# Transformer block with gated mixing, dilated attention and product-key experts

A Trainium2 kernel in raw Bass, and a series of changes to it. Each change is traced through the code, then its result is given.

Four engine programs and a DMA program on the sync queue run side by side and are ordered only by counting semaphores. Five token tiles, the last one with 32 sample tokens, pass through a norm, the input projections, a gated mixing stage, attention and the output projection. An expert phase of 34 steps follows. For each step Pool gathers sixteen rows per partition of `u_tab` and of `v_tab` into rings of eight and four slots, DVE forms the products in `hid`, ACT applies the Gelu and builds a scaled `diag`, and PE accumulates into `acc`. During the steps of one tile, `route` chooses the experts of the next one from the results of `queries` and `key_scores`, and `route_link` counts the links inside each route.

## The inputs

The reference program's inputs, by name, type and shape:

~~~text
x_prompt: float32 [1, 512, 1024]
x_sample: float32 [8, 4, 1024]
cache_k_win: float32 [1, 8, 1024, 12, 64]
cache_v_win: float32 [1, 8, 1024, 12, 64]
attn_norm: float32 [1, 1024]
w_in: float32 [1, 1024, 2816]
ln_v_g: float32 [1, 256]
ln_v_b: float32 [1, 256]
w_s: float32 [1, 4, 128, 128]
b_s: float32 [1, 4, 128]
w_out: float32 [1, 1024, 1024]
ffn_norm: float32 [1, 1024]
peer_w_q: float32 [1, 1024, 2048]
peer_sub_keys: float32 [1, 8, 2, 128, 128]
peer_u: float32 [1, 16384, 1024]
peer_v: float32 [1, 16384, 1024]
final_norm: float32 [1024]
~~~

## The kernel

This version passes the check below. Parts that the changes do not touch are left out, as marked.

~~~python
import math
from contextlib import ExitStack
import numpy as np
import concourse.bass as bass
from concourse import mybir
from concourse.alu_op_type import AluOpType as ALU
ACT = mybir.ActivationFunctionType
AX = mybir.AxisListType
F32 = mybir.dt.float32
U32 = mybir.dt.uint32
P = 128
D = 1024
KD = D // P
SEQ = 512
NB, NS = 8, 4
NSAMP = NB * NS
PAST = 1024
DA, DB, NH, HD = 256, 768, 12, 64
GA = 4
PAIRS = NH // 2
TOK = SEQ + NSAMP
TILES = [(t * P, P) for t in range(SEQ // P)] + [(SEQ, NSAMP)]
NT = len(TILES)
SAMP = NT - 1
HALF = DB // 2
CHUNKS = [("uv", 0, 2 * DA)] + [(n, 2 * DA + i * DB + j * HALF, HALF)
                                for i, n in enumerate("qkv") for j in range(2)]
BRANCHES = ((128, 1), (512, 4), (2048, 16))
NEG = -1e30
EPS = 1e-6
STRIDED = 128
NEAR = 512
CK = STRIDED + NEAR
NEWK = NSAMP
SROWS = NH * NS
SCOLS = CK + NEWK
HEADS = 8
NKEYS = 128
TOPK = 16
SLOTS = HEADS * TOPK
UR, VR = 8, 4
GROUPS = P // NSAMP
LINKS = 13
STEPS = [HEADS] * (NT - 1) + [HEADS // GROUPS]
FIRST = [sum(STEPS[:t]) for t in range(NT)]
NSTEP = sum(STEPS)
def build(nc, x_p, x_s, k_cache, v_cache, gains, w_in, ln_gb, w_sT, b_sT, w_out, w_q, keysT, u_tab, v_tab,
# ... lines 48 to 50 left out
    with ctx:
        def sb(name, n, dt=F32):
            return ctx.enter_context(nc.sbuf_tensor(name, [P, n], dt))
        def sem(name):
            return ctx.enter_context(nc.semaphore(name))
# ... lines 56 to 61 left out
        def cut(area, a, *dims):
            n = math.prod(dims)
            v = area[:, a:a + n]
            if len(dims) == 2:
                v = v.rearrange("p (a b) -> p a b", a=dims[0])
            if len(dims) == 3:
                v = v.rearrange("p (a b c) -> p a b c", a=dims[0], b=dims[1])
            return v
        W_SLOTS = 4
# ... lines 71 to 86 left out
        QB = 344
        q_blk = [cut(area_x, 3 * SCOLS + 1024 + s * QB, QB) for s in range(2)]
        def blocks_of(q, r0, c0):
            w = SROWS + 2 * NS
            v = q[r0:r0 + HD, 0:PAIRS * w + 2 * NS]
            return v[:, c0:c0 + PAIRS * w].rearrange("p (r w) -> p r w", w=w)[:, :, 0:NS]
# ... lines 93 to 104 left out
        w_s32 = sb("w_s32", GA * NS)
        w_sb = sb("w_sb", GA * NSAMP)
        bs = sb("bs", 2 * GA)
        tril = sb("tril", P)
        blockm = sb("blockm", NSAMP)
        rope = sb("rope", NT * 32)
        rope_ab = sb("rope_ab", 4 * 96)
        iota = sb("iota", TOPK)
        small = sb("small", 24)
        eps = sb("eps", 1)
        lnst = sb("lnst", NT * 8)
        att = sb("att", 3 * 8)
        eid = sb("eid", NSTEP * TOPK, U32)
        gate = sb("gate", NSTEP * TOPK)
        u_idx = sb("u_idx", UR, U32)
        v_idx = sb("v_idx", VR, U32)
        hid = sb("hid", TOPK)
        gelu = sb("gelu", TOPK)
        wts = sb("wts", TOPK)
        ident4 = sb("ident4", NSAMP)
        diag = [cut(area_c, s * P, P) for s in range(VR)]
        q_row = cut(area_c, 512, 2 * P)
        q_col = cut(area_c, 768, 2, P)
        s_cur = cut(area_v, NT * D, 2, NKEYS)
        s_left = cut(area_v, NT * D + 256, 2, NKEYS)
        cand = cut(area_c, 1024, TOPK * TOPK)
        cand_left = cut(area_c, 1280, TOPK * TOPK)
        hot = [cut(area_v, NT * D + 512 + c * 256, TOPK, TOPK) for c in range(2)]
        tops = cut(area_c, 1536, HEADS, TOPK)
        eid_samp = cut(area_c, 1664, SLOTS)
        gate_samp = cut(area_c, 1792, SLOTS)
        rt = cut(area_c, 1920, 9 * TOPK)
        rtu = sb("rtu", 5 * TOPK, U32)
        val = [rt[:, c * TOPK:(c + 1) * TOPK] for c in range(2)]
        idf = [rt[:, (2 + c) * TOPK:(3 + c) * TOPK] for c in range(2)]
# ... lines 140 to 147 left out
        bank = [ctx.enter_context(nc.psum_tensor(f"bank{i}", [P, 2, 512], F32)) for i in range(4)]
        def half(i):
            return bank[i // 2][:, i % 2, :]
        def wide(i, n):
            return bank[i].rearrange("p a b -> p (a b)")[:, 0:n]
# ... lines 153 to 173 left out
        out_done, x2_ready, squared2, xn_ready = sem("out_done"), sem("x2_ready"), sem("squared2"), sem("xn_ready")
        xn_turned, xnT_ready = sem("xn_turned"), sem("xnT_ready")
        qz = sem("qz")
        q_done, q_copied, q_turned, qT_copied = sem("q_done"), sem("q_copied"), sem("q_turned"), sem("qT_copied")
        s_done, s_ready = sem("s_done"), sem("s_ready")
        tops_exped = sem("tops_exped")
        u_landed = [sem(f"u_landed{s}") for s in range(UR)]
        v_landed = [sem(f"v_landed{s}") for s in range(VR)]
        u_free, v_free = sem("u_free"), sem("v_free")
        staged = sem("staged")
        gelu_done, w_ready, diag_ready = sem("gelu_done"), sem("w_ready"), sem("diag_ready")
        passed = sem("passed")
        eid_ready, eid_samp_ready = sem("eid_ready"), sem("eid_samp_ready")
        route_link = sem("route_link")
        acc_read, y_squared, y_ready = sem("acc_read"), sem("y_squared"), sem("y_ready")
        block = ctx.enter_context(nc.Block())
        N_CONST = 1 + 1 + NT + 1 + 2 * NB + 7 + GROUPS
        UNITS = [(c, t) for c in range(len(CHUNKS)) for t in range(NT)]
        QK = [(c, t) for c, t in UNITS if CHUNKS[c][0] in "qk"]
        qk_at = {u: i for i, u in enumerate(QK)}
        N_QKV = len(UNITS) - NT
        ATT = [(h, t) for h in range(NH) for t in range(NT - 1)] + [("s", b) for b in range(NB)]
        N_PROMPT = NH * (NT - 1)
        NOUT = 2 * 2 * NT
        MIXED = NT
        def span(u):
            return (P, (u[1] + 1) * P) if u[0] != "s" else (SROWS, SCOLS)
        def wait_apart(engine, what, value):
            engine.wait_ge(what, value)
            engine.sem_inc(passed, 1)
        def peer_x(t):
            return NSAMP if t == SAMP else P
        @block.sync
        def _(sp):
            for t, (a, n) in enumerate(TILES):
                src = x_p[a:a + n, :] if t < SAMP else x_s
                sp.dma_start(x[0:n, t, :], src).then_inc(x_in[t], 16)
                if t == 0:
                    sp.dma_start(gain[:], gains[0:1, :].broadcast_to([P, D])).then_inc(gain_in, 16)
                    sp.dma_start(ident[:], ident_c).then_inc(consts_in, 16)
            def load_w(c):
                s = c % W_SLOTS
                _, a, n = CHUNKS[c]
                sp.dma_start(w_ring[s][:, :, 0:n],
                             w_in[:, a:a + n].rearrange("(k p) n -> p k n", p=P)).then_inc(w_in_sem[s], 16)
            load_w(0)
            sp.dma_start(lngb, ln_gb.rearrange("(o a) d -> o a d", o=1).broadcast_to([P, 2, DA])).then_inc(consts_in, 16)
            for t, (a, n) in enumerate(TILES):
                sp.dma_start(rope[0:n, 32 * t:32 * t + 32], rope_c[a:a + n, :]).then_inc(consts_in, 16)
            load_w(1)
            sp.dma_start(w_s[:].rearrange("p (g i) -> p g i", g=GA), w_sT.rearrange("g j i -> j g i")).then_inc(consts_in, 16)
            for b in range(NB):
                sp.dma_start(w_s32[b * NS:(b + 1) * NS, :].rearrange("p (g i) -> p g i", g=GA),
                             w_sT[:, 0:NS, 0:NS].rearrange("g j i -> j g i")).then_inc(consts_in, 16)
                sp.dma_start(bs[b * NS:(b + 1) * NS, GA:2 * GA], b_sT[0:NS, :]).then_inc(consts_in, 16)
            sp.dma_start(bs[:, 0:GA], b_sT).then_inc(consts_in, 16)
            sp.dma_start(tril[:], tril_c).then_inc(consts_in, 16)
            sp.dma_start(blockm[0:NSAMP, :], blockm_c).then_inc(consts_in, 16)
            sp.dma_start(iota[:], iota_c).then_inc(consts_in, 16)
            sp.dma_start(logc, logc_c).then_inc(consts_in, 16)
            sp.dma_start(smask[0:SROWS, :], smask_c).then_inc(consts_in, 16)
            sp.dma_start(snew[0:SROWS], snew_c).then_inc(consts_in, 16)
            for g in range(GROUPS):
                sp.dma_start(ident4[g * NSAMP:(g + 1) * NSAMP, :], ident_c[0:NSAMP, 0:NSAMP]).then_inc(consts_in, 16)
            load_w(2)
            load_w(3)
# ... lines 240 to 245 left out
            for c, t in QK:
                if CHUNKS[c][0] == "k":
# ... lines 248 to 250 left out
                    j = CHUNKS[c][1] - 2 * DA - DB
                    sp.dma_start(dst[a:a + n, j:j + HALF], k_stage[i - 2 * NT][0:n, :]).then_inc(kv_out, 16)
            sp.wait_ge(qkv_read, N_QKV)
            for t, (a, n) in enumerate(TILES):
                dst, a = (v_p, a) if t < SAMP else (v_s, 0)
                sp.dma_start(dst[a:a + n, :], v_tok[0:n, t, :]).then_inc(kv_out, 16)
            sp.dma_start(gv_s, vn[0:NSAMP, SAMP, :]).then_inc(kv_out, 16)
            sp.wait_ge(proj_done, len(UNITS))
            for b in range(NB):
# ... lines 260 to 275 left out
            for t, (a, n) in enumerate(TILES):
                sp.wait_ge(y_ready, t + 1)
                dst = y_p[a:a + n, :] if t < SAMP else y_s
                sp.dma_start(dst, x[0:n, t, :]).then_inc(y_out, 16)
            sp.wait_ge(y_out, 16 * NT)
            sp.wait_ge(kv_out, 16 * (2 * NT + NT + 1))
        @block.tensor
        def _(pe):
            pe.wait_ge(consts_in, 16 * N_CONST)
            def turn(out, src, n):
                return pe.transpose(out, src, ident[0:n, 0:n])
# ... lines 287 to 294 left out
            def turn_qk(i):
                c, t = QK[i]
                n = TILES[t][1]
                pe.wait_ge(roped, i + 1)
                if i >= 2:
                    pe.wait_ge(qkT_ready, i - 1)
                else:
                    pe.wait_ge(hT_ready, NT)
                src = q_stage[i % 3] if CHUNKS[c][0] == "q" else k_stage[i - 2 * NT]
                for j in range(3):
                    mm = turn(half(4 + i % 2)[:, j * P:j * P + n], src[0:n, j * P:(j + 1) * P], n)
                mm.then_inc(qk_turned, 1)
# ... lines 307 to 325 left out
            def gmlp(t):
                n = TILES[t][1]
                if t >= 2:
                    pe.wait_ge(gated, t - 1)
                for g in range(GA):
                    lhs = w_s[:, g * P:(g + 1) * P] if t < SAMP else w_sb[0:n, g * NSAMP:(g + 1) * NSAMP]
                    mm = pe.matmul(half(4 + t % 2)[0:n, g * HD:(g + 1) * HD], lhs, vn[0:n, t, g * HD:(g + 1) * HD],
                                   start=True, stop=True)
                mm.then_inc(mixed_done, 1)
            def turn_gated(t):
                n = TILES[t][1]
                pe.wait_ge(gated, t + 1)
                if t >= 2:
                    pe.wait_ge(gT_ready, t - 1)
                for k in range(2):
                    mm = turn(half(6 + t % 2)[:, k * P:k * P + n], u_tok[0:n, t, k * P:(k + 1) * P], n)
                mm.then_inc(g_turned, 1)
# ... lines 343 to 369 left out
            def turn_probs(u):
                r, n = span(ATT[u])
                pe.wait_ge(normed, u + 1)
                if u >= 2:
                    pe.wait_ge(pT_ready, u - 1)
                for j, a in enumerate(range(0, n, P)):
                    w = min(P, n - a)
                    mm = turn(half(4 + u % 2)[0:w, j * r:(j + 1) * r], score[u % 3][0:r, a:a + w], r)
                mm.then_inc(p_turned, 1)
# ... lines 379 to 408 left out
            def turn_xn(t):
                a, n = TILES[t]
                pe.wait_ge(xn_ready, t + 1)
                if t >= 2:
                    pe.wait_ge(xnT_ready, t - 1)
                for k in range(KD):
                    mm = turn(bank[2 + t % 2][:, k // 4, (k % 4) * P:(k % 4) * P + n], xn[0:n, t, k * P:(k + 1) * P], n)
                mm.then_inc(xn_turned, 1)
# ... lines 417 to 424 left out
                    for c in range(2):
                        for k in range(KD):
                            mm = pe.matmul(bank[t % 2][0:n, c, :], featT[:, k, a:a + n], w_o[:, k, c * 512:(c + 1) * 512],
                                           start=(k == 0), stop=(k == KD - 1))
                    mm.then_inc(out_done, 1)
                if t >= 1:
                    turn_xn(t - 1)
            def queries(t, h, n_done):
                a, n = TILES[t]
                pe.wait_ge(q_copied, n_done)
                for k in range(KD):
                    mm = pe.matmul(ps_q[0:n, 0:2 * P], featT[:, k, a:a + n], wq[:, k, bass.ds(h * 2 * P, 2 * P)],
                                   start=(k == 0), stop=(k == KD - 1))
                mm.then_inc(q_done, 1)
            def turn_queries(t, n_done):
                n = TILES[t][1]
                wait_apart(pe, q_copied, n_done + 1)
                for c in range(2):
                    mm = turn(ps_qT[:, c * P:c * P + n], q_row[0:n, c * P:(c + 1) * P], n)
                mm.then_inc(q_turned, 1)
            def key_scores(t, h, n_done):
                n = TILES[t][1]
                pe.wait_ge(qT_copied, n_done + 1)
                pe.wait_ge(s_ready, n_done)
                for c in range(2):
                    mm = pe.matmul(ps_s[0:n, c * NKEYS:(c + 1) * NKEYS], q_col[:, c, 0:n],
                                   keys[:, bass.ds((2 * h + c) * NKEYS, NKEYS)], start=True, stop=True)
                mm.then_inc(s_done, 1)
            def slot(t, g, j):
                n = peer_x(t)
                s = j % VR
                pe.wait_ge(diag_ready, g * TOPK + j + 1)
                pe.wait_ge(v_landed[s], (g * (TOPK // VR) + j // VR + 1) * 16)
                for c in range(2):
                    mm = pe.matmul(acc[0:n, c, :], diag[s][:, 0:n], v_ring[s][:, c * 512:(c + 1) * 512],
                                   start=False, stop=False, skip_group_check=True)
                mm.then_inc(v_free, 1)
            def step(t, g, nxt):
                for j in range(TOPK):
                    slot(t, g, j)
                    if nxt and j == 3:
                        queries(nxt[0], nxt[1], nxt[2])
                    if nxt and j == 7:
                        turn_queries(nxt[0], nxt[2])
                    if nxt and j == 11:
                        key_scores(nxt[0], nxt[1], nxt[2])
# ... lines 471 to 477 left out
            for t in range(NT):
# ... lines 479 to 486 left out
                if t == 0:
                    mm.then_inc(v_free, VR)
                last = STEPS[t] - 1
                with pe.Fori(0, last) as i:
# ... lines 491 to 493 left out
        def _(act):
            def copy(out, src, scale=1.0):
                return nc.scalar.activation(out, src, ACT.Copy, scale=scale)
            ssq, rms = small[:, 0:8], small[:, 8:16]
            def root(t, summed, k, done):
                n = TILES[t][1]
                act.wait_ge(summed, k + 1)
                nc.scalar.activation(rms[0:n, t:t + 1], ssq[0:n, t:t + 1], ACT.Sqrt, scale=1.0 / D,
                                     bias=eps[0:n, :]).then_inc(done, 1)
            def square(t):
                n = TILES[t][1]
                act.wait_ge(x_in[t], 16)
                if t >= 2:
                    act.wait_ge(h_turned, t - 1)
                nc.scalar.activation(h_stage[t % 2][0:n, :], x[0:n, t, :], ACT.Square,
                                     accum_out=ssq[0:n, t:t + 1]).then_inc(summed, 1)
                root(t, summed, t, squared)
            def copy_turned(t, src_done, done):
                a, n = TILES[t]
                act.wait_ge(src_done, t + 1)
                for c in range(2):
                    src = bank[2 + t % 2][:, c, :].rearrange("p (k n) -> p k n", k=4)[:, :, 0:n]
                    ins = copy(featT[:, 4 * c:4 * c + 4, a:a + n], src)
                ins.then_inc(done, 1)
            act.wait_ge(eps_set, 1)
            for t in range(NT + 1):
                if t < NT:
# ... lines 521 to 523 left out
            def copy_qkT(i):
                c, t = QK[i]
                a, n = TILES[t]
                act.wait_ge(qk_turned, i + 1)
                dst = qT if CHUNKS[c][0] == "q" else kT
                b = (c - 1) % 2 * 3
                src = half(4 + i % 2)[:, 0:3 * P].rearrange("p (k n) -> p k n", k=3)[:, :, 0:n]
                copy(dst[:, b:b + 3, a:a + n], src).then_inc(qkT_ready, 1)
            for u, (c, t) in enumerate(UNITS):
                kind = CHUNKS[c][0]
                n = TILES[t][1]
                if kind == "uv":
                    st = lnst[0:n, 8 * t:8 * t + 8]
                    act.wait_ge(ln_stats, t + 1)
                    nc.scalar.activation(st[:, 5:6], st[:, 7:8], ACT.Sqrt, bias=eps[0:n, :]).then_inc(ln_root, 1)
                else:
                    act.wait_ge(proj_done, u + 1)
                    if kind == "v":
                        dst = v_tok[0:n, t, (c - 5) * HALF:(c - 4) * HALF]
                    else:
                        i = qk_at[c, t]
                        if kind == "q" and i >= 3:
                            act.wait_ge(qk_turned, i - 2)
                        dst = (q_stage[i % 3] if kind == "q" else k_stage[i - 2 * NT])[0:n, :]
                    copy(dst, half(u % 3)[0:n, 0:HALF], HD ** -0.5 if kind == "q" else 1.0).then_inc(qkv_read, 1)
                if u >= 2 and UNITS[u - 2] in qk_at:
                    copy_qkT(qk_at[UNITS[u - 2]])
            for t, (a, n) in enumerate(TILES):
                act.wait_ge(g_turned, t + 1)
                src = half(6 + t % 2)[:, 0:2 * P].rearrange("p (k n) -> p k n", k=2)[:, :, 0:n]
                copy(featT[:, 0:2, a:a + n], src).then_inc(gT_ready, 1)
            def exps(u):
                r, n = span(ATT[u])
                act.wait_ge(masked, u + 1)
                st = att[:, 8 * (u % 3):8 * (u % 3) + 8]
                nc.scalar.activation(score[u % 3][0:r, 0:n], score[u % 3][0:r, 0:n], ACT.Exp, bias=st[0:r, 1:2],
                                     accum_out=st[0:r, 2:3]).then_inc(exped, 1)
            def copy_pT(u):
                r, n = span(ATT[u])
                act.wait_ge(p_turned, u + 1)
                if u >= 2:
                    act.wait_ge(pv_done, u - 1)
                if ATT[u][0] != "s":
                    copy(probT[u % 2][:, 0:n], half(4 + u % 2)[:, 0:n]).then_inc(pT_ready, 1)
                else:
                    m = CK // P * SROWS
                    copy(probT[u % 2][:, 0:m], half(4 + u % 2)[:, 0:m])
                    copy(probT[u % 2][0:NEWK, m:m + SROWS], half(4 + u % 2)[0:NEWK, m:m + SROWS]).then_inc(pT_ready, 1)
            for u in range(len(ATT) + 1):
                if u < len(ATT):
                    exps(u)
                if u >= 1:
                    copy_pT(u - 1)
            act.wait_ge(pv_done, len(ATT))
            act.wait_ge(kv_out, 16 * (3 * NT + 1))
            for t in range(NT + 1):
                if t < NT:
                    n = TILES[t][1]
                    act.wait_ge(x2_ready, t + 1)
                    nc.scalar.activation(xn[0:n, t, :], x[0:n, t, :], ACT.Square,
                                         accum_out=ssq[0:n, t:t + 1]).then_inc(summed, 1)
                    root(t, summed, NT + t, squared2)
                if t >= 1:
                    copy_turned(t - 1, xn_turned, xnT_ready)
            def copy_q(t, k):
                n = TILES[t][1]
                act.wait_ge(q_done, k + 1)
                copy(q_row[0:n, :], ps_q[0:n, 0:2 * P]).then_inc(q_copied, 1)
            def copy_qT(t, k):
                n = TILES[t][1]
                act.wait_ge(q_turned, k + 1)
                copy(q_col[:, :, 0:n], ps_qT[:, 0:2 * P].rearrange("p (c n) -> p c n", c=2)[:, :, 0:n]).then_inc(qT_copied, 1)
            def copy_s(t, k):
                n = TILES[t][1]
                act.wait_ge(s_done, k + 1)
                act.wait_ge(route_link, k * LINKS)
                copy(s_cur[0:n], ps_s[0:n, 0:2 * NKEYS].rearrange("p (c n) -> p c n", c=2)).then_inc(s_ready, 1)
            def exp_tops(t):
                n = TILES[t][1]
                act.wait_ge(route_link, (t + 1) * HEADS * LINKS)
                nc.scalar.activation(tops[0:n], tops[0:n], ACT.Exp).then_inc(tops_exped, 1)
            def step(t, g, nxt, gates_of):
                n = peer_x(t)
                act.wait_ge(u_free, UR + (g + 1) * TOPK)
                act.wait_ge(w_ready, g)
                nc.scalar.activation(gelu[:], hid[:], ACT.Gelu).then_inc(gelu_done, 1)
                act.wait_ge(w_ready, g + 1)
                for j in range(TOPK):
                    act.wait_ge(v_free, g * TOPK + j + 1)
                    eye = ident if t < SAMP else ident4
                    nc.scalar.activation(diag[j % VR][:, 0:n], eye[:, 0:n], ACT.Copy,
                                         scale=wts[:, j:j + 1]).then_inc(diag_ready, 1)
                    if gates_of is not None and j == 2:
                        exp_tops(gates_of)
                    if nxt and j == 7:
                        copy_q(nxt[0], nxt[1])
                    if nxt and j == 11:
                        copy_qT(nxt[0], nxt[1])
                if nxt:
                    copy_s(nxt[0], nxt[1])
            act.wait_ge(gated, NT)
            for k in range(HEADS + 1):
                copy_q(k // HEADS, k)
                copy_qT(k // HEADS, k)
                copy_s(k // HEADS, k)
                if k == HEADS - 1:
                    exp_tops(0)
            for t in range(NT):
                n = TILES[t][1]
                last = STEPS[t] - 1
                with act.Fori(0, last) as i:
                    step(t, i + FIRST[t], (t + 1, i + FIRST[t] + HEADS + 1) if t < SAMP else None, None)
                step(t, last + FIRST[t], (t + 2, last + FIRST[t] + HEADS + 1) if t + 2 < NT else None,
                     t + 1 if t < SAMP else None)
                act.wait_ge(v_free, VR + (FIRST[t] + STEPS[t]) * TOPK)
                copy(x[0:n, t, :], acc[0:n].rearrange("p a b -> p (a b)")).then_inc(acc_read, 1)
                act.wait_ge(acc_read, t + 1)
                nc.scalar.activation(xn[0:n, t, :], x[0:n, t, :], ACT.Square,
                                     accum_out=ssq[0:n, t:t + 1]).then_inc(summed, 1)
                root(t, summed, 2 * NT + t, y_squared)
        @block.vector
        def _(dve):
            made_ops = [0]
            vec = nc.vector
            def then(ins):
                made_ops[0] += 1
                ins.then_inc(dv, 1)
                dve.wait_ge(dv, made_ops[0])
            rms, rstd = small[:, 8:16], small[:, 16:24]
            def scaled_norm(t, out, src):
                n = TILES[t][1]
                then(vec.reciprocal(rstd[0:n, t:t + 1], rms[0:n, t:t + 1]))
                return vec.scalar_tensor_tensor(out=out, in0=src, scalar=rstd[0:n, t:t + 1], in1=gain[0:n, :],
                                                op0=ALU.mult, op1=ALU.mult)
            vec.memset(eps[:], EPS).then_inc(eps_set, 1)
            dve.wait_ge(gain_in, 16)
            for t, (a, n) in enumerate(TILES):
                dve.wait_ge(squared, t + 1)
                scaled_norm(t, h_stage[t % 2][0:n, :], x[0:n, t, :]).then_inc(h_ready, 1)
            dve.wait_ge(consts_in, 16 * N_CONST)
            w3 = w_s[:].rearrange("p (g i) -> p g i", g=GA)
            vec.tensor_tensor(w3, w3, tril[:].unsqueeze(1).to_broadcast([P, GA, P]), ALU.mult)
# ... lines 666 to 686 left out
            def rotate(i, u):
# ... lines 688 to 698 left out
                then(vec.tensor_tensor(ab[:, 1, :, 8:16], xr[:, :, 0:8], cs[:, 3].to_broadcast([n, nh, 8]), ALU.mult))
                vec.tensor_tensor(xr[:, :, 0:16], ab[:, 0], ab[:, 1], ALU.add).then_inc(roped, 1)
            for u, (c, t) in enumerate(UNITS):
                if CHUNKS[c][0] == "uv":
# ... lines 703 to 714 left out
            def mask_max(u):
# ... lines 716 to 721 left out
                if unit[0] != "s":
                    then(vec.tensor_tensor_reduce(out=score[u % 3][:, 0:n], in0=wide(u % 2, n), in1=logc[:, 512 - n:512],
                                                  scale=1.0, scalar=-3e38, op0=ALU.add, op1=ALU.max,
                                                  accum_out=st[:, 0:1]))
                    vec.tensor_scalar(st[:, 1:2], st[:, 0:1], -1.0, None, ALU.mult).then_inc(masked, 1)
                else:
                    b = unit[1]
# ... lines 729 to 736 left out
            def normalise(u):
                r, n = span(ATT[u])
                st = att[:, 8 * (u % 3):8 * (u % 3) + 8]
                dve.wait_ge(exped, u + 1)
                then(vec.reciprocal(st[0:r, 3:4], st[0:r, 2:3]))
                vec.tensor_scalar(score[u % 3][0:r, 0:n], score[u % 3][0:r, 0:n], st[0:r, 3:4], None,
                                  ALU.mult).then_inc(normed, 1)
# ... lines 744 to 768 left out
            def norm_x2(t):
                n = TILES[t][1]
                dve.wait_ge(squared2, t + 1)
                scaled_norm(t, xn[0:n, t, :], x[0:n, t, :]).then_inc(xn_ready, 1)
            for t in range(NT + 1):
                if t < NT:
                    n = TILES[t][1]
                    dve.wait_ge(out_done, t + 1)
                    vec.tensor_tensor(x[0:n, t, :], x[0:n, t, :], wide(t % 2, D)[0:n], ALU.add).then_inc(x2_ready, 1)
                if t >= 1:
                    norm_x2(t - 1)
            def route(t, h, k, link):
                n = TILES[t][1]
                sc = [s_cur[0:n, c, :] for c in range(2)]
                sl = [s_left[0:n, c, :] for c in range(2)]
                wait_apart(dve, s_ready, k + 1)
                for c in range(2):
                    ins = vec.max(val[c][0:n, 0:8], sc[c])
# ... lines 787 to 813 left out
                vec.tensor_scalar(digit[0][0:n, :], pos[0:n, :], 4, None, ALU.logical_shift_right)
                ins = vec.tensor_scalar(digit[1][0:n, :], pos[0:n, :], TOPK - 1, None, ALU.bitwise_and)
                link(ins)
                for c in range(2):
                    ins = vec.tensor_tensor(hot[c][0:n], digit[c][0:n, :].unsqueeze(2).to_broadcast([n, TOPK, TOPK]),
                                      iota[0:n, :].unsqueeze(1).to_broadcast([n, TOPK, TOPK]), ALU.is_equal)
                link(ins)
                for c in range(2):
                    ins = vec.tensor_tensor(hot[c][0:n], hot[c][0:n], idf[c][0:n, :].unsqueeze(1).to_broadcast([n, TOPK, TOPK]),
                                      ALU.mult)
                link(ins)
                for c in range(2):
                    ins = vec.tensor_reduce(pick[c][0:n, :], hot[c][0:n], AX.X, ALU.add)
                link(ins)
                ins = vec.tensor_scalar(eidf[0:n, :], pick[0][0:n, :], float(NKEYS), None, ALU.mult)
                link(ins)
                dst = (eid[0:n, bass.ds(k * TOPK, TOPK)] if t < SAMP
                       else eid_samp[0:n, bass.ds(h * TOPK, TOPK)])
                vec.tensor_tensor(dst, eidf[0:n, :], pick[1][0:n, :], ALU.add).then_inc(
                    eid_ready if t < SAMP else eid_samp_ready, 1)
            def linker(start):
                done = [0]
                def link(ins):
                    done[0] += 1
                    ins.then_inc(route_link, 1)
                    wait_apart(dve, route_link, start + done[0])
                return link
            def finish_gates(t):
                n = TILES[t][1]
                dve.wait_ge(tops_exped, t + 1)
                g3 = (gate[0:n, FIRST[t] * TOPK:(FIRST[t] + HEADS) * TOPK] if t < SAMP
                      else gate_samp[0:n, :]).rearrange("p (h k) -> p h k", h=HEADS)
                then(vec.tensor_reduce(den8[0:n, :], tops[0:n], AX.X, ALU.add))
                then(vec.reciprocal(rden8[0:n, :], den8[0:n, :]))
                then(vec.tensor_tensor(g3, tops[0:n], rden8[0:n, :].unsqueeze(2).to_broadcast([n, HEADS, TOPK]), ALU.mult))
                if t == SAMP:
                    a, m = FIRST[t] * TOPK, SLOTS // GROUPS
                    dve.wait_ge(eid_samp_ready, HEADS)
                    for g in range(GROUPS):
                        ins = vec.tensor_copy(eid[g * NSAMP:(g + 1) * NSAMP, a:a + m],
                                              eid_samp[0:NSAMP, g * m:(g + 1) * m])
                    ins.then_inc(eid_ready, STEPS[SAMP])
                    for g in range(GROUPS):
                        ins = vec.tensor_copy(gate[g * NSAMP:(g + 1) * NSAMP, a:a + m], gate_samp[0:NSAMP, g * m:(g + 1) * m])
                    then(ins)
            def finish_y(t):
                n = TILES[t][1]
                s = rstd[0:n, t:t + 1]
                dve.wait_ge(y_squared, t + 1)
                then(vec.reciprocal(s, rms[0:n, t:t + 1]))
                vec.scalar_tensor_tensor(out=x[0:n, t, :], in0=x[0:n, t, :], scalar=s, in1=gain[0:n, :],
                                         op0=ALU.mult, op1=ALU.mult).then_inc(y_ready, 1)
            def set_x(t):
                if t < SAMP:
                    ins = vec.tensor_copy(x_cur, xn[:, t, :])
                else:
                    for g in range(GROUPS):
                        ins = vec.tensor_copy(x_cur[g * NSAMP:(g + 1) * NSAMP, :], xn[0:NSAMP, t, :])
                return ins
            def step(t, g, h, route_tile):
                dve.wait_ge(gelu_done, g)
                for j in range(TOPK):
                    s = j % UR
                    dve.wait_ge(u_landed[s], (g * (TOPK // UR) + j // UR + 1) * 16)
                    ins = vec.tensor_tensor_reduce(out=u_ring[s], in0=u_ring[s], in1=x_cur, scale=1.0, scalar=0.0,
                                                   op0=ALU.mult, op1=ALU.add, accum_out=hid[:, j:j + 1])
                    ins.then_inc(u_free, 1)
                dve.wait_ge(gelu_done, g + 1)
                dve.wait_ge(diag_ready, g * TOPK)
                vec.tensor_tensor(wts[:], gelu[:], gate[:, bass.ds(g * TOPK, TOPK)], ALU.mult).then_inc(w_ready, 1)
                if route_tile is not None:
                    k = g + HEADS
                    route(route_tile, h, k, linker(k * LINKS))
            dve.wait_ge(xn_turned, NT)
            dve.wait_ge(xnT_ready, NT)
            for h in range(HEADS):
                route(0, h, h, linker(h * LINKS))
            ins = set_x(0)
            ins.then_inc(u_free, UR)
            dve.wait_ge(u_free, UR)
            finish_gates(0)
            for t in range(NT):
                last = STEPS[t] - 1
                with dve.Fori(0, last) as i:
                    step(t, i + FIRST[t], i, t + 1 if t < SAMP else None)
                step(t, last + FIRST[t], last, t + 1 if t < SAMP else None)
                if t < SAMP:
                    then(set_x(t + 1))
# ... lines 902 to 905 left out
                if t < SAMP:
                    finish_gates(t + 1)
            finish_y(SAMP)
        @block.gpsimd
        def _(pool):
            pool.wait_ge(kv_out, 16 * (3 * NT + 1))
            pool.wait_ge(qkT_ready, len(QK))
            for s in range(2):
                nc.gpsimd.memset(q_blk[s], 0.0).then_inc(qz, 1)
            pool.wait_ge(qz, 2)
            for b in range(NB):
                if b >= 2:
                    pool.wait_ge(scored, N_PROMPT + b - 1)
                for s in range(2):
                    dst = blocks_of(q_blk[b % 2], HD * s, NS * s)
                    ins = nc.gpsimd.tensor_copy(dst, qT[HD * s:HD * s + HD, :, SEQ + NS * b:SEQ + NS * b + NS])
                ins.then_inc(qb_ready, 1)
            def gather(ring, indices, s, table, column, landed, n_staged):
                nc.gpsimd.tensor_copy(indices[:, s:s + 1], eid[:, bass.ds(column, 1)]).then_inc(staged, 1)
                wait_apart(pool, staged, n_staged)
                nc.gpsimd.indirect_dma_start(
                    out=ring[s], out_offset=None, in_=table,
                    in_offset=bass.IndirectOffsetOnAxis(ap=indices[:, s:s + 1], axis=0)).then_inc(landed[s], 16)
            pool.wait_ge(eid_ready, 1)
            for j in range(TOPK):
                pool.wait_ge(u_free, j + 1)
                gather(u_ring, u_idx, j % UR, u_tab, j, u_landed, j + 1)
            def step(g, more):
                if more:
                    wait_apart(pool, eid_ready, g + 2)
                for j in range(TOPK):
                    before = (g * 2 + 1) * TOPK + (2 * j if more else j)
                    if more:
                        wait_apart(pool, u_free, (g + 1) * TOPK + j + 1)
                        gather(u_ring, u_idx, j % UR, u_tab, (g + 1) * TOPK + j, u_landed, before + 1)
                    wait_apart(pool, v_free, g * TOPK + j + 1)
                    gather(v_ring, v_idx, j % VR, v_tab, g * TOPK + j, v_landed, before + (2 if more else 1))
            with pool.Fori(0, NSTEP - 1) as g:
                step(g, True)
            step(NSTEP - 1, False)
def counts_log(dist, reach):
    c = sum(((dist >= 0) & (dist <= w // d * d) & (dist % d == 0) & reach).astype(np.int64) for w, d in BRANCHES)
    return np.where(c > 0, np.log(np.maximum(c, 1)), NEG).astype(np.float32)
def shape_tables():
    r = np.arange(P)
    ident = np.eye(P, dtype=np.float32)
    logc = counts_log(r[:, None] - np.arange(512)[None, :] + 384, True)
    m = np.arange(STRIDED)
    first = 16 * (m // NS) + m % NS
# ... lines 955 to 957 left out
    q = np.tile(np.arange(NS), NH)
# ... lines 959 to 961 left out
    pos = np.concatenate([np.arange(SEQ), PAST + np.tile(np.arange(NS), NB)]).astype(np.float32)
# ... lines 963 to 967 left out
    iota = np.tile(np.arange(TOPK, dtype=np.float32), (P, 1))
# ... lines 969 to 973 left out
def kernel(x_prompt, x_sample, cache_k_win, cache_v_win, attn_norm, w_in, ln_v_g, ln_v_b, w_s, b_s, w_out,
# ... lines 975 to 992 left out
    for name, a in arrays.items():
        a = np.ascontiguousarray(a)
        feeds["in_" + name] = a
        aps[name] = nc.dram_tensor("in_" + name, a.shape, mybir.dt.from_np(a.dtype), kind="ExternalInput").ap()
    for name, shape in outs.items():
        aps[name] = nc.dram_tensor("out_" + name, shape, F32, kind="ExternalOutput").ap()
# ... lines 999 to 1005 left out
~~~

## The check

Each version is built for the chip and then run in the instruction-level simulator with its race detector on. The run must end, and the outputs must be finite and agree with the reference within bounds. A version can fail by a data race (a PSUM bank conflict among them), a semaphore race, a deadlock, NaN or inf, wrong values, a read of memory that it has not written, or a refusal by the build. The simulator fills memory that was never written with NaN and refuses most reads of bytes that still belong to an earlier tile.

## Change 1, to the kernel above

~~~diff
--- before.py
+++ after.py
@@ -199,8 +199,8 @@
         def span(u):
             return (P, (u[1] + 1) * P) if u[0] != "s" else (SROWS, SCOLS)
         def wait_apart(engine, what, value):
+            engine.wait_ge(consts_in, 16 * N_CONST)
             engine.wait_ge(what, value)
-            engine.sem_inc(passed, 1)
         def peer_x(t):
             return NSAMP if t == SAMP else P
         @block.sync
~~~

The change makes `wait_apart` wait on `consts_in` before the requested semaphore and no longer increment `passed` afterwards. Two things are to be checked: whether consecutive waits in `gather`, `step` and `link` each hold back the following instruction with no `sem_inc` between them, and whether `consts_in` reaches and stays at `16 * N_CONST` for every engine that calls `wait_apart`.

At the start of Pool's `step`, the calls for `eid_ready` and `u_free` now put four `wait_ge` in a row before the `tensor_copy` of `gather`. `key_scores` already places waits on `qT_copied` and `s_ready` back to back, and DVE's `step` does so with `gelu_done` and `diag_ready`. The Trainium skill, page "DMA: Bandwidth & Descriptors", puts a DMA's semaphore wait on the issuing sequencer before dispatch, so the wait on `staged` holds the indirect DMA. The wait on `route_link` holds the next link as the plain `dve.wait_ge` in `then` holds the instruction behind it. No printed line waits on `passed`; its increments ordered nothing.

`N_CONST` is 1 + 1 + 5 + 1 + 16 + 7 + 4 = 35. The sync program issues one `ident`, one `lngb`, five `rope`, one `w_s`, sixteen for `w_s32` and `bs`, seven single tables and four `ident4`: 35 DMAs of 16, none behind a printed wait. The value 560 is their full sum and no printed line lowers it. PE and DVE wait for it near their start anyway, and the loads need nothing from Pool, so every caller passes.

Verdict: it passes the check.

Result: the version passed the check.

## Change 2, to the kernel above

~~~diff
--- before.py
+++ after.py
@@ -445,7 +445,8 @@
             def key_scores(t, h, n_done):
                 n = TILES[t][1]
                 pe.wait_ge(qT_copied, n_done + 1)
-                pe.wait_ge(s_ready, n_done)
+                if not isinstance(n_done, int) or n_done:
+                    pe.wait_ge(s_ready, n_done)
                 for c in range(2):
                     mm = pe.matmul(ps_s[0:n, c * NKEYS:(c + 1) * NKEYS], q_col[:, c, 0:n],
                                    keys[:, bass.ds((2 * h + c) * NKEYS, NKEYS)], start=True, stop=True)
@@ -871,7 +872,6 @@
                         ins = vec.tensor_copy(x_cur[g * NSAMP:(g + 1) * NSAMP, :], xn[0:NSAMP, t, :])
                 return ins
             def step(t, g, h, route_tile):
-                dve.wait_ge(gelu_done, g)
                 for j in range(TOPK):
                     s = j % UR
                     dve.wait_ge(u_landed[s], (g * (TOPK // UR) + j // UR + 1) * 16)
~~~

The change makes the `s_ready` wait in `key_scores` conditional on a nonzero count and removes the wait on `gelu_done` at the start of the DVE `step`. Two things are to be checked: whether `ps_s` is free when `key_scores` first writes it, and whether the previous step's Gelu has read `hid` before `tensor_tensor_reduce` writes it again.

`ps_s` is written by `key_scores` and read by ACT's `copy_s`, which raises `s_ready` by one per call. A call with n_done = 0 has no `copy_s` before it, and its old wait was for zero, met by a semaphore that has never risen. What holds this call is `pe.wait_ge(qT_copied, n_done + 1)`: ACT raises that count in `copy_qT`, which its program places after all copies of the attention and output stages and after `x2_ready` reached five. Any other call passes the new condition and still waits for n_done copies.

`hid[:, j:j + 1]` is written by `tensor_tensor_reduce` and read by the Gelu, one `gelu_done` increment per step. Take step 5: the Gelu of step 4 is the fifth increment, and in step 4 DVE stood at `dve.wait_ge(gelu_done, g + 1)`, a wait for five, before writing `wts`. The products of step 5 follow in DVE's program. `FIRST` is 0, 8, 16, 24, 32, so the numbering runs on over tile edges, and step 0 follows no Gelu.

Verdict: it passes the check.

Result: the version passed the check.

## Change 3, to the kernel above

~~~diff
--- before.py
+++ after.py
@@ -116,8 +116,8 @@
         att = sb("att", 3 * 8)
         eid = sb("eid", NSTEP * TOPK, U32)
         gate = sb("gate", NSTEP * TOPK)
-        u_idx = sb("u_idx", UR, U32)
-        v_idx = sb("v_idx", VR, U32)
+        u_idx = sb("u_idx", TOPK, U32)
+        v_idx = sb("v_idx", TOPK, U32)
         hid = sb("hid", TOPK)
         gelu = sb("gelu", TOPK)
         wts = sb("wts", TOPK)
@@ -180,10 +180,9 @@
         u_landed = [sem(f"u_landed{s}") for s in range(UR)]
         v_landed = [sem(f"v_landed{s}") for s in range(VR)]
         u_free, v_free = sem("u_free"), sem("v_free")
-        staged = sem("staged")
+        staged, made = sem("staged"), sem("made")
         gelu_done, w_ready, diag_ready = sem("gelu_done"), sem("w_ready"), sem("diag_ready")
         passed = sem("passed")
-        eid_ready, eid_samp_ready = sem("eid_ready"), sem("eid_samp_ready")
         route_link = sem("route_link")
         acc_read, y_squared, y_ready = sem("acc_read"), sem("y_squared"), sem("y_ready")
         block = ctx.enter_context(nc.Block())
@@ -638,7 +637,7 @@
                 act.wait_ge(v_free, VR + (FIRST[t] + STEPS[t]) * TOPK)
                 copy(x[0:n, t, :], acc[0:n].rearrange("p a b -> p (a b)")).then_inc(acc_read, 1)
                 act.wait_ge(acc_read, t + 1)
-                nc.scalar.activation(xn[0:n, t, :], x[0:n, t, :], ACT.Square,
+                nc.scalar.activation(acc[0:n].rearrange("p a b -> p (a b)"), x[0:n, t, :], ACT.Square,
                                      accum_out=ssq[0:n, t:t + 1]).then_inc(summed, 1)
                 root(t, summed, 2 * NT + t, y_squared)
         @block.vector
@@ -829,8 +828,8 @@
                 link(ins)
                 dst = (eid[0:n, bass.ds(k * TOPK, TOPK)] if t < SAMP
                        else eid_samp[0:n, bass.ds(h * TOPK, TOPK)])
-                vec.tensor_tensor(dst, eidf[0:n, :], pick[1][0:n, :], ALU.add).then_inc(
-                    eid_ready if t < SAMP else eid_samp_ready, 1)
+                ins = vec.tensor_tensor(dst, eidf[0:n, :], pick[1][0:n, :], ALU.add)
+                link(ins)
             def linker(start):
                 done = [0]
                 def link(ins):
@@ -848,12 +847,8 @@
                 then(vec.tensor_tensor(g3, tops[0:n], rden8[0:n, :].unsqueeze(2).to_broadcast([n, HEADS, TOPK]), ALU.mult))
                 if t == SAMP:
                     a, m = FIRST[t] * TOPK, SLOTS // GROUPS
-                    dve.wait_ge(eid_samp_ready, HEADS)
                     for g in range(GROUPS):
-                        ins = vec.tensor_copy(eid[g * NSAMP:(g + 1) * NSAMP, a:a + m],
-                                              eid_samp[0:NSAMP, g * m:(g + 1) * m])
-                    ins.then_inc(eid_ready, STEPS[SAMP])
-                    for g in range(GROUPS):
+                        vec.tensor_copy(eid[g * NSAMP:(g + 1) * NSAMP, a:a + m], eid_samp[0:NSAMP, g * m:(g + 1) * m])
                         ins = vec.tensor_copy(gate[g * NSAMP:(g + 1) * NSAMP, a:a + m], gate_samp[0:NSAMP, g * m:(g + 1) * m])
                     then(ins)
             def finish_y(t):
@@ -920,26 +915,31 @@
                     dst = blocks_of(q_blk[b % 2], HD * s, NS * s)
                     ins = nc.gpsimd.tensor_copy(dst, qT[HD * s:HD * s + HD, :, SEQ + NS * b:SEQ + NS * b + NS])
                 ins.then_inc(qb_ready, 1)
-            def gather(ring, indices, s, table, column, landed, n_staged):
-                nc.gpsimd.tensor_copy(indices[:, s:s + 1], eid[:, bass.ds(column, 1)]).then_inc(staged, 1)
-                wait_apart(pool, staged, n_staged)
+            def gather(ring, slot, table, idx, j, landed):
                 nc.gpsimd.indirect_dma_start(
-                    out=ring[s], out_offset=None, in_=table,
-                    in_offset=bass.IndirectOffsetOnAxis(ap=indices[:, s:s + 1], axis=0)).then_inc(landed[s], 16)
-            pool.wait_ge(eid_ready, 1)
+                    out=ring[slot], out_offset=None, in_=table,
+                    in_offset=bass.IndirectOffsetOnAxis(ap=idx[:, j:j + 1], axis=0),
+                    engine_sem=made).then_inc(landed[slot], 16)
+            pool.wait_ge(route_link, LINKS)
+            nc.gpsimd.tensor_copy(u_idx[:], eid[:, 0:TOPK]).then_inc(staged, 1)
+            pool.wait_ge(staged, 1)
             for j in range(TOPK):
                 pool.wait_ge(u_free, j + 1)
-                gather(u_ring, u_idx, j % UR, u_tab, j, u_landed, j + 1)
+                gather(u_ring, j % UR, u_tab, u_idx, j, u_landed)
             def step(g, more):
+                wait_apart(pool, made, TOPK + g * 2 * TOPK)
+                nc.gpsimd.tensor_copy(v_idx[:], u_idx[:]).then_inc(staged, 1)
+                pool.wait_ge(staged, g * 2 + 2)
                 if more:
-                    wait_apart(pool, eid_ready, g + 2)
+                    wait_apart(pool, route_link, (g + 2) * LINKS)
+                    nc.gpsimd.tensor_copy(u_idx[:], eid[:, bass.ds((g + 1) * TOPK, TOPK)]).then_inc(staged, 1)
+                    pool.wait_ge(staged, g * 2 + 3)
                 for j in range(TOPK):
-                    before = (g * 2 + 1) * TOPK + (2 * j if more else j)
                     if more:
                         wait_apart(pool, u_free, (g + 1) * TOPK + j + 1)
-                        gather(u_ring, u_idx, j % UR, u_tab, (g + 1) * TOPK + j, u_landed, before + 1)
+                        gather(u_ring, j % UR, u_tab, u_idx, j, u_landed)
                     wait_apart(pool, v_free, g * TOPK + j + 1)
-                    gather(v_ring, v_idx, j % VR, v_tab, g * TOPK + j, v_landed, before + (2 if more else 1))
+                    gather(v_ring, j % VR, v_tab, v_idx, j, v_landed)
             with pool.Fori(0, NSTEP - 1) as g:
                 step(g, True)
             step(NSTEP - 1, False)
~~~

The change stages `u_idx` and `v_idx` once per step, tracks gathers with `made`, replaces `eid_ready` and `eid_samp_ready` by `route_link`, and sends the last Square's output to `acc`. Two things are to be checked: whether each `route` raises `route_link` exactly `LINKS` times, its `eid` write included, and whether the sample columns that `finish_gates` writes in `eid` are complete before Pool copies them.

`linker(k * LINKS)` gives route k a base of 13k, and each `link` waits for that base plus its own number. Only a route of 13 links fits: fewer would starve the next route's waits, more would let them pass ahead of their own instruction. The diff turns the `eid` write into `link(ins)`, which makes 14, and leaves `LINKS = 13`.

`pool.wait_ge(route_link, LINKS)` therefore opens on the link after the `eidf` multiplication. DVE issues the `eid` write only after its own wait for the same 13. Directly behind Pool's wait, `nc.gpsimd.tensor_copy(u_idx[:], eid[:, 0:TOPK])` reads columns 0 to 15, which nothing has written.

The sample columns are unguarded too: at g = 31 Pool waits for 33 * 13 = 429, reached in the 31st route, while `finish_gates` fills columns 512 onward after the 40th. The Square also writes `acc` after `acc_read` has risen, and no printed PE line waits for its `summed`. Both lie many steps later; Pool's first copy reads unwritten memory before either.

Verdict: it reads memory that it has not written, or goes out of bounds.

Result: the version read memory that it had not written, or went out of bounds.

~~~text
RuntimeError: Attempt to read data for sbuf tensor eid (id: 27) accessed memory that's uninitialized
~~~

## Change 4, to the kernel above

~~~diff
--- before.py
+++ after.py
@@ -605,7 +605,6 @@
             def step(t, g, nxt, gates_of):
                 n = peer_x(t)
                 act.wait_ge(u_free, UR + (g + 1) * TOPK)
-                act.wait_ge(w_ready, g)
                 nc.scalar.activation(gelu[:], hid[:], ACT.Gelu).then_inc(gelu_done, 1)
                 act.wait_ge(w_ready, g + 1)
                 for j in range(TOPK):
~~~

The change removes the ACT wait on `w_ready` at `g` that stood before the Gelu in `step`. Two things are to be checked: whether DVE has finished reading `gelu` for the previous step before ACT overwrites it, across loop iterations and tile boundaries alike, and whether the remaining wait on `u_free` guarantees that all columns of `hid` are written before the Gelu reads them.

DVE reads `gelu` for step g-1 in `vec.tensor_tensor(wts[:], gelu[:]`, whose completion brings `w_ready` to g. In step g-1 ACT stood at `act.wait_ge(w_ready, g + 1)`, there a wait for g, before its sixteen `diag` activations, and the Gelu of step g comes later in ACT's program. The deleted line asked for the same g a second time. `FIRST` is 0, 8, 16, 24, 32; each `Fori(0, last)` runs all but a tile's last step and the call after it runs that one, so g goes from 0 to 33 without a gap. At g = 0 the wait was for zero.

Column j of `hid` comes from one `tensor_tensor_reduce`, which raises `u_free` by one. `ins.then_inc(u_free, UR)` after `set_x(0)` adds 8 once. The remaining wait asks for 8 + 16(g + 1), so all products of steps 0 to g must have completed. Products of step g+1 cannot fill the count, because DVE first waits for `gelu_done` at g + 1. The Gelu finds all sixteen columns written.

Verdict: it passes the check.

Result: the version passed the check.
